# A change to a kernel

A Trainium2 kernel in raw Bass. Each change is traced through the code before it is run; then its result is given, and at the end why.

## The inputs

From the reference program:

~~~python
D_MODEL = 1024
BATCH = 1
SEQ = 512
DEPTH = 2
GRID_W = 64
CTX_LEN = 256
N_MIXERS = 2
GLA_HEADS = 4
GLA_DK = D_MODEL // 2
GLA_DV = D_MODEL
GLA_HEAD_K = GLA_DK // GLA_HEADS
GLA_HEAD_V = GLA_DV // GLA_HEADS
GLA_GATE_RANK = 16
GLA_TAU = 16.0
GLA_CHUNK = 64
LRU_WIDTH = D_MODEL
LRU_BLOCKS = 4
LRU_BLOCK = LRU_WIDTH // LRU_BLOCKS
LRU_C = 8.0
CONV_W = 4
CONV_LEFT = 2
FFN_HIDDEN = -(-8 * D_MODEL // (3 * 256)) * 256
EPS = 1e-6
kernel_name = "hybrid_gla_rglru_prefix_dit"
_drawn_inputs = setup_inputs
def setup_inputs(seed: int = 0) -> dict:
    key = jax.random.key(seed)
    ks = list(jax.random.split(key, 32))
    n_gla = (DEPTH + 1) // 2
    n_lru = DEPTH // 2
    D = D_MODEL
    nrm = lambda k, shape, s: jax.random.normal(k, shape, jnp.float32) * s
    u_a = jax.random.uniform(ks[21], (n_lru, 2, LRU_WIDTH), jnp.float32, 0.9, 0.999)
    s_root = u_a ** (1.0 / LRU_C)
    return {
        'x': nrm(ks[0], (BATCH, SEQ, D), 1.0),
        'c': nrm(ks[1], (BATCH, D), 1.0),
        'ctx': nrm(ks[2], (BATCH, CTX_LEN, D), 1.0),
        'c_ctx': nrm(ks[3], (D,), 1.0),
        'norm_mix_g': 1.0 + nrm(ks[4], (DEPTH, D), 0.1),
        'norm_ffn_g': 1.0 + nrm(ks[5], (DEPTH, D), 0.1),
        'w_mod': nrm(ks[6], (DEPTH, D, 6 * D), D ** -0.5),
        'b_mod': nrm(ks[7], (DEPTH, 6 * D), 0.02),
        'gla_w_in': nrm(ks[8], (n_gla, D, 2 * GLA_DK + 2 * GLA_DV), D ** -0.5),
        'gla_gate_w1': nrm(ks[9], (n_gla, 2, D, GLA_GATE_RANK), D ** -0.5),
        'gla_gate_w2': nrm(ks[10], (n_gla, 2, GLA_GATE_RANK, GLA_DK), GLA_GATE_RANK ** -0.5),
        'gla_gate_b': nrm(ks[11], (n_gla, 2, GLA_DK), 0.5),
        'gla_head_norm_g': 1.0 + nrm(ks[12], (n_gla, GLA_HEAD_V), 0.1),
        'gla_w_out': nrm(ks[13], (n_gla, GLA_DV, D), GLA_DV ** -0.5),
        'lru_w_in': nrm(ks[14], (n_lru, D, 2 * LRU_WIDTH), D ** -0.5),
        'lru_conv_w': nrm(ks[15], (n_lru, CONV_W, LRU_WIDTH), CONV_W ** -0.5),
        'lru_conv_b': nrm(ks[16], (n_lru, LRU_WIDTH), 0.02),
        'lru_gate_a_w': nrm(ks[17], (n_lru, 2, LRU_BLOCKS, LRU_BLOCK, LRU_BLOCK), LRU_BLOCK ** -0.5),
        'lru_gate_a_b': nrm(ks[18], (n_lru, 2, LRU_WIDTH), 0.1),
        'lru_gate_x_w': nrm(ks[19], (n_lru, 2, LRU_BLOCKS, LRU_BLOCK, LRU_BLOCK), LRU_BLOCK ** -0.5),
        'lru_gate_x_b': nrm(ks[20], (n_lru, 2, LRU_WIDTH), 0.1),
        'lru_lambda': jnp.log(s_root) - jnp.log1p(-s_root),
        'lru_w_out': nrm(ks[22], (n_lru, LRU_WIDTH, D), LRU_WIDTH ** -0.5),
        'ffn_w1': nrm(ks[23], (DEPTH, D, FFN_HIDDEN), D ** -0.5),
        'ffn_w3': nrm(ks[24], (DEPTH, D, FFN_HIDDEN), D ** -0.5),
        'ffn_w2': nrm(ks[25], (DEPTH, FFN_HIDDEN, D), FFN_HIDDEN ** -0.5),
        'final_norm_g': 1.0 + nrm(ks[26], (D,), 0.1),
    }
def setup_inputs(seed=0):
    import zlib
    import numpy as np
    out = dict(_drawn_inputs(seed))
    spreads = {}
    factors = {'lru_gate_a_b': 4.921}
    for name, (base, spread) in spreads.items():
        noise = np.random.default_rng([zlib.crc32(name.encode()), seed]).standard_normal(out[name].shape)
        drawn = base * np.exp(spread * noise) if base else spread * noise
        out[name] = __import__('jax').numpy.asarray(drawn.astype(out[name].dtype))
    for name, factor in factors.items():
        out[name] = (out[name] * factor).astype(out[name].dtype)
    return out
~~~

## The kernel

This version passes the check below. Parts that the changes do not touch are left out, as marked.

~~~python
from contextlib import ExitStack, contextmanager
import concourse.bass as bass
from concourse import mybir
P = 128
F32 = mybir.dt.float32
F32R = mybir.dt.float32r
BF16 = mybir.dt.bfloat16
I32 = mybir.dt.int32
ALU = mybir.AluOpType
ACT = mybir.ActivationFunctionType
LAT, CTX = 512, 256
TOK = LAT + CTX
D = 1024
KT = D // P
# ... lines 15 to 25 left out
FFN_PARTS = [(0, 8), (8, 8), (16, 6)]
CONV_W = 4
LRU_C = 8.0
DK_SCALE = float(P) ** -0.5
BOTH = [(0, 0, LAT), (1, LAT, CTX)]
ONLY_LAT = [(0, 0, LAT)]
Q_TURN = 0
Q_STAT = [[4, 58], [0, 0]]
Q_T = 5
Q_HEAD = 6
PER_HEAD = 10
Q_NG = Q_HEAD + HEADS * PER_HEAD
Q_OUT0 = Q_NG + 2 * HEADS
Q_STAT[0][1] = Q_OUT0 + 4
Q_FFN0 = Q_STAT[0][1] + 1
# ... lines 41 to 48 stand in the diff
C_GATE1 = 0
C_HEAD = 1
C_G = C_HEAD + 2 * HEADS
# ... lines 52 to 58 stand in the diff
SEC_FIRST = [1, 0]
SEC_HEAD = 2
V_BMOD, V_NMIX, V_NFFN = 0, 96, 112
V_C, V_GB, V_HN, V_CW, V_CB, V_BA, V_BX, V_LAM, V_END = 0, 16, 24, 26, 58, 66, 82, 98, 114
class Steps:
    def __init__(self, eng, sem):
        self.eng, self.sem, self.base, self.k, self.i, self.per = eng, sem, 0, 0, 0, 0
    def mark(self, ins):
        ins.then_inc(self.sem, 1)
        self.k += 1
    def wait(self):
        self.eng.wait_ge(self.sem, self.base + self.i * self.per + self.k)
    def link(self, ins):
        self.mark(ins)
        self.wait()
    @contextmanager
    def loop(self, n, per):
        self.base, self.k, self.per = self.base + self.k, 0, per
        with self.eng.Fori(0, n) as i:
            self.i = i
            yield i
        assert self.k == per, (self.k, per)
        self.base, self.k, self.i, self.per = self.base + n * per, 0, 0, 0
def build(nc, x, c, ctx_in, c_ctx, norm_mix_g, norm_ffn_g, w_mod, b_mod, gla_w_in, gla_gate_w1, gla_gate_w2,
# ... lines 83 to 85 left out
    with es:
# ... lines 87 to 94 left out
        KB = 1024
        X_AT, A_AT, H_AT = region(24 * KB), region(48 * KB), region(48 * KB)
        W_AT, M_AT, T_AT = region(48 * KB), region(8 * KB), region(24 * KB)
# ... lines 98 to 102 left out
        xres = place("xres", [P, KT, TOK], F32, X_AT)
        a_hi = place("a_hi", [P, KT, TOK], F32R, A_AT)
        a_lo = place("a_lo", [P, KT, TOK], F32R, A_AT + 24 * KB)
        h_hi = place("h_hi", [P, 8, TOK], F32R, H_AT)
        h_lo = place("h_lo", [P, 8, TOK], F32R, H_AT + 24 * KB)
        raw = [place(f"raw{b}", [P, 8, 256], F32, W_AT + 8 * KB * b) for b in range(2)]
        w_hi = [place(f"w_hi{b}", [P, 8, 256], F32R, W_AT + 8 * KB * (2 + b)) for b in range(2)]
# ... lines 110 to 138 left out
        GAP = 2
        UW = LAT + GAP + CTX
        lru_o = place("lru_o", [P, 8, LAT], F32, H_AT)
        lru_y = place("lru_y", [P, 2, LAT], F32, H_AT + 16 * KB)
        gates_r = place("gates_r", [P, 4, 2, TOK], F32, H_AT + 20 * KB)
        U_AT = H_AT + 44 * KB
        u_hi = place("u_hi", [P, 2, TOK], F32R, T_AT)
        u_lo = place("u_lo", [P, 2, TOK], F32R, T_AT + 6 * KB)
        scan_h = [place(f"scan_h{b}", [P, 2, TOK], F32, T_AT + 6 * KB * b) for b in range(2)]
        u_pad = place("u_pad", [P, 2, UW + 4], F32, T_AT + 12 * KB)
# ... lines 149 to 154 stand in the diff
        region(512)
        ident = small("ident", [P, P])
        ones = small("ones", [P, P])
        mask = small("mask", [P, 2, P])
        resets = small("resets", [P, NCH, CHUNK], BF16)
        vec = small("vec", [P, 2, P])
        cs = small("cs", [P, KT, 2])
        mod = small("mod", [P, 2 * 6, KT, 2])
        gain = small("gain", [P, 4, KT, 2])
        decay = small("decay", [P, 2, NCH])
        lru_c = small("lru_c", [P, 2, 16])
# ... lines 166 to 172 left out
        def sem(name):
            return es.enter_context(nc.semaphore(name))
        consts_made, pads_made = sem("consts_made"), sem("pads_made")
        vec_loaded, x_loaded = sem("vec_loaded"), sem("x_loaded")
        first_loaded = [[sem(f"first_loaded{b}_{k}") for k in range(4)] for b in range(2)]
        vec_turned, vec_ready, cs_ready = sem("vec_turned"), sem("vec_ready"), sem("cs_ready")
        raw_loaded = [sem(f"raw_loaded{b}") for b in range(2)]
        hi_ready, lo_ready = sem("hi_ready"), sem("lo_ready")
# ... lines 181 to 187 stand in the diff
        squared, summed, scaled, hi_split, a_ready = (sem("squared"), sem("summed"), sem("scaled"),
                                                      sem("hi_split"), sem("a_ready"))
        z_logged, cum_ready, exps_ready = sem("z_logged"), sem("cum_ready"), sem("exps_ready")
        o_squared, o_summed, rinv_ready, gated = (sem("o_squared"), sem("o_summed"), sem("rinv_ready"),
                                                  sem("gated"))
        hid_ready = sem("hid_ready")
        early_hi, early_split = sem("early_hi"), sem("early_split")
        conv_done, u_ready, sig_done, tanh_done, a_sq, factor, root, scanned, lruc_ready = (
            sem("conv_done"), sem("u_ready"), sem("sig_done"), sem("tanh_done"), sem("a_sq"), sem("factor"),
            sem("root"), sem("scanned"), sem("lruc_ready"))
        u_rounded = sem("u_rounded")
        y_rooted, final_g_loaded, stored = sem("y_rooted"), sem("final_g_loaded"), sem("stored")
        l_exp, l_w = sem("l_exp"), sem("l_w")
# ... lines 201 to 214 left out
        def plus(i, k):
            return (i[0] + k, i[1], i[2]) if isinstance(i, tuple) else i + k
        def par(i):
            return (i[0] if isinstance(i, tuple) else i) % 2
        def wait_done(eng, q):
            eng.wait_ge(duo_done, whole(q) + 1)
        def wait_moved(eng, q):
            eng.wait_ge(duo_moved[par(q)], half(q) + 1)
        def moved(ins, q):
            ins.then_inc(duo_moved[par(q)], 1)
# ... lines 225 to 229 left out
        def _(sp):
            def raw_free(ch):
                if isinstance(ch, tuple) or ch >= 2:
                    sp.wait_ge(lo_ready, whole(ch) - 1)
            def load(ch, first, second):
                raw_free(ch)
                for dst, src in (first, second):
                    sp.dma_start(dst, src).then_inc(raw_loaded[par(ch)], 16)
            def columns(ch, w, col, rows=8):
                r = raw[par(ch)]
                v = w.rearrange("(k p) n -> p k n", p=P)
                m = rows // 2
                load(ch, (r[:, 0:m], v[:, 0:m, bass.ds(col, 256)]), (r[:, m:rows], v[:, m:rows, bass.ds(col, 256)]))
# ... lines 243 to 247 left out
            def mod_section(s, pieces=range(8)):
                mod_pieces(8 * (s - SEC_HEAD), s // 6, (s % 6) * D, pieces)
            def rows(dst, src):
# ... lines 251 to 264 left out
            def first_section(b):
                sec = SEC_FIRST[b]
# ... lines 267 to 307 left out
            def ffn_loads(layer, section):
                ch = C_FFN0 if layer == 0 else C_FFN1
                for part, (first, n) in enumerate(FFN_PARTS):
# ... lines 311 to 316 left out
                    with sp.Fori(begin, n // 2) as i:
                        columns((ch, 2, i), ffn_w1[layer], first * P + 256 * i)
                        columns((ch + 1, 2, i), ffn_w3[layer], first * P + 256 * i)
                    ch += n
                    w2 = ffn_w2[layer, first * P:(first + n) * P]
                    with sp.Fori(0, 2) as i:
                        for b in range(2):
                            columns((ch + b, 2, i), w2, 512 * i + 256 * b, rows=n)
                    ch += 4
# ... lines 326 to 346 stand in the diff
            ffn_loads(1, 11)
            sp.wait_ge(mod_used, 2 + 8 * 10)
            sp.dma_start(final_g[:], final_norm_g.partition_broadcast(P)).then_inc(final_g_loaded, 16)
            y_dram = out[0].rearrange("(t p) n -> t p n", p=P)
            for t in range(4):
                wait_moved(sp, Q_FINAL + t)
                sp.dma_start(y_dram[t], y_rows[t][:]).then_inc(stored, 16)
            sp.wait_ge(stored, 64)
        @block.gpsimd
        def _(pool):
            pool.memset(raw[0][:, :, 0:P], 0.0).then_inc(pads_made, 1)
# ... lines 358 to 373 left out
            pool.memset(mask[CHUNK:P, 1, 0:CHUNK], 0.0).then_inc(consts_made, 1)
            def low(ch, cols=256):
                b = par(ch)
                pool.wait_ge(hi_ready, whole(ch) + 1)
                pool.tensor_tensor(w_lo[b][:, :, 0:cols], raw[b][:, :, 0:cols],
                                   w_hi[b][:, :, 0:cols].bitcast(F32), ALU.subtract).then_inc(lo_ready, 1)
            low(C_GATE1, P)
# ... lines 381 to 387 stand in the diff
                pool.tensor_copy(a_hi[:, m, 0:LAT], lru_o[:, m]).then_inc(early_hi, 1)
                pool.wait_ge(early_hi, m + 1)
                pool.tensor_tensor(a_lo[:, m, 0:LAT], lru_o[:, m], a_hi[:, m, 0:LAT].bitcast(F32),
                                   ALU.subtract).then_inc(early_split, 1)
            with pool.Fori(0, (CHUNKS - C_OUT1 - 2) // 2) as i:
                for b in range(2):
                    low((C_OUT1 + 2 + b, 2, i))
        @block.tensor
        def _(pe):
            def duo_wait(q):
                if isinstance(q, tuple) or q >= 2:
                    pe.wait_ge(duo_moved[par(q)], half(q))
            def chunk_wait(ch):
                pe.wait_ge(hi_ready, whole(ch) + 1)
# ... lines 402 to 404 left out
            def tile_pair(ch, q, parts, act_hi, act_lo, rows=8, ready=None, pieces=None, cols=(0, 1), k0=0,
                          by_row=True):
                chunk_wait(ch)
                duo_wait(q)
                ps, hi, lo = duo(par(q)), w_hi[par(ch)], w_lo[par(ch)]
                by_row = by_row and ready is not None
                order = [(t, k) for k in range(rows) for t in cols] if by_row else [(t, k) for t in cols for k in range(rows)]
                for n_, (t, k) in enumerate(order):
                    if ready is not None and t == cols[0]:
                        ready(k)
                    if pieces is not None and n_ % rows == rows // 2:
                        pieces(n_ // rows)
                    first, last = k == 0, k == rows - 1
                    wh, wl = hi[:, k0 + k, t * P:(t + 1) * P], lo[:, k0 + k, t * P:(t + 1) * P]
                    for part, s, n in parts:
                        begin = first and not (by_row and part == 1 and t != cols[0])
                        pe.matmul(tile_out(ps, t, part, n), wh, act_hi[:, k, s:s + n], start=begin, stop=False,
                                  skip_group_check=True)
                    for part, s, n in parts:
                        pe.matmul(tile_out(ps, t, part, n), wh, act_lo[:, k, s:s + n], start=False, stop=False,
                                  skip_group_check=True)
                    for part, s, n in parts:
                        mm = pe.matmul(tile_out(ps, t, part, n), wl, act_hi[:, k, s:s + n], start=False, stop=last,
                                       skip_group_check=True)
                return mm
            def a_wait(key):
                return lambda k: pe.wait_ge(a_ready, A_READY[key] + k + 1)
            def split_wait(layer):
                def wait(k):
                    if layer == 0:
                        pe.wait_ge(a_ready, A_READY[("out", 0)] + k + 1)
                    elif k < 6:
                        pe.wait_ge(early_split, k + 1)
                    else:
                        pe.wait_ge(a_ready, A_READY[("out", 1)] + k - 5)
                return wait
            def mod_piece(s, p):
                u = plus(p, 8 * (s - SEC_HEAD)) if not isinstance(s, tuple) else (8 * (s[0] - SEC_HEAD) + p, 8, s[2])
                if p in (0, 4) or isinstance(p, tuple) and p[0] in (0, 4):
                    pe.wait_ge(mod_rowed, 2 * whole(s) + (p // 4 if not isinstance(p, tuple) else p[2]))
                    if p == 0 and isinstance(s, tuple):
                        pe.wait_ge(mod_ready, 2)
                pe.wait_ge(mod_loaded[par(p)], 16 * (half(u) + 1))
                at_ = P * (p % 4 if not isinstance(p, tuple) else p[0])
                for k in range(KT):
                    mm = pe.matmul(mod_psum[0:2, at_:at_ + P], cs[:, k], mod_ring[par(p)][:, k], start=k == 0,
                                   stop=k == KT - 1, skip_group_check=True)
                mm.then_inc(mod_used, 1)
            def turn(s, h):
                reg = isinstance(h, tuple)
                pe.wait_ge(mod_rowed, 2 * whole(s) + (h[2] if reg else h) + 1)
                c0 = turn_column(s) + 8 * (h[2] if reg else h)
                for p in range(4):
                    out_ = vec_psum[:, bass.ds(c0 + 2 * p, 2)]
                    mm = pe.matmul(out_, sec_rows[:, p * P:(p + 1) * P], ident[0:2, 0:2], start=True, stop=True,
                                   skip_group_check=True)
                mm.then_inc(mod_turned, 1)
# ... lines 462 to 502 left out
            tile_pair(C_GATE1, Q_T, BOTH, a_hi, a_lo, ready=a_wait(("prep", 0, 0)), cols=(0,)).then_inc(duo_done, 1)
            wait_moved(pe, Q_T)
            with pe.Fori(0, HEADS) as h:
# ... lines 506 to 527 left out
                sec = (SEC_HEAD, 1, h)
# ... lines 529 to 551 left out
                for g, (d, chunks) in enumerate(STATE_GROUPS):
# ... lines 553 to 560 left out
                    if g == 1:
                        wait_moved(pe, plus(q0, 5))
# ... lines 563 to 566 left out
                for g in range(4):
                    wait_moved(pe, plus(q0, 5 + g)) if g >= 2 else None
# ... lines 569 to 587 left out
                mm.then_inc(duo_done, 1)
                turn(sec, 1)
            with pe.Fori(0, 2) as i:
                for b in range(2):
                    rms_sum((Q_NG + 2 * b, 4, i), BOTH, o_sum[b], o_summed, 2 * i + b + 1)
                    tile_pair((C_G + b, 2, i), (Q_NG + 2 * b + 1, 4, i), BOTH, a_hi, a_lo,
                              pieces=lambda p: mod_piece(6, (2 * b + p, 4, i))).then_inc(duo_done, 1)
                turn(6, (0, 1, i))
# ... lines 596 to 604 stand in the diff
                                  ready=split_wait(layer) if b == 0 else None).then_inc(duo_done, 1)
            def ffn(layer, parts):
                ch, q = (C_FFN0, Q_FFN0) if layer == 0 else (C_FFN1, Q_FFN1)
                mod_pair(7 if layer == 0 else 11, 0)
                rms_sum(Q_STAT[layer][1], parts, sqsum, summed, SUMMED[2 * layer + 1])
                turn(7 if layer == 0 else 11, 0)
                mod_pair(7 if layer == 0 else 11, 1)
                turn(7 if layer == 0 else 11, 1)
                hb = 0 if layer == 0 else FT // 2
                for part, (first, n) in enumerate(FFN_PARTS):
                    with pe.Fori(0, n // 2) as i:
                        tile_pair((ch, 2, i), (q, 2, i), parts, a_hi, a_lo,
                                  ready=a_wait(("prep", layer, 1)) if part == 0 else None).then_inc(duo_done, 1)
                        tile_pair((ch + 1, 2, i), (q + 1, 2, i), parts, a_hi, a_lo).then_inc(duo_done, 1)
                    ch, q, hb = ch + n, q + n, hb + n // 2
                    with pe.Fori(0, 2) as i:
                        for b in range(2):
                            rd = (lambda k: pe.wait_ge(hid_ready, hb - n // 2 + k // 2 + 1) if k % 2 == 0 else None)
                            tile_pair((ch + b, 2, i), (q + b, 2, i), parts, h_hi, h_lo, rows=n,
                                      ready=rd if b == 0 else None, by_row=False).then_inc(duo_done, 1)
                    ch, q = ch + 4, q + 4
            def mod_pair(s, half_):
                for p in range(4 * half_, 4 * half_ + 4):
                    mod_piece(s, p)
            project_out(0, BOTH)
            ffn(0, BOTH)
            mod_pair(8, 0)
            rms_sum(Q_STAT[1][0], BOTH, sqsum, summed, SUMMED[2])
# ... lines 633 to 650 stand in the diff
            wait_moved(pe, Q_FINAL - 1)
            for t in range(4):
                q = Q_FINAL + t
                duo_wait(q)
                for f in range(KT):
                    mm = pe.transpose(duo(q)[:, f // 4, (f % 4) * P:(f % 4 + 1) * P], xres[:, f, t * P:(t + 1) * P],
                                      ident[:])
                mm.then_inc(duo_done, 1)
# ... lines 659 to 672 stand in the diff
            def tile_psum(q, t, part):
                ps = duo(par(q))
                return ps[:, t, :] if part == 0 else ps[:, 2, t * CTX:(t + 1) * CTX]
            def square(pair, n, width):
                if not isinstance(pair, tuple) and pair >= 2 or isinstance(pair, tuple) and pair[0] >= 2:
                    act.wait_ge(summed, whole(pair) - 1)
                act.activation(sq[par(pair)][:, :, 0:width], xres[:, bass.ds(2 * whole(n), 2), 0:width], ACT.Square
                               ).then_inc(squared, 1)
            def prep(layer, which, parts):
# ... lines 682 to 684 left out
                for part, s, w in parts:
                    ins = act.activation(rinv[:, s:s + w], tile_psum(q, 0, part), ACT.Sqrt, bias=eps[:, 0:1],
                                         scale=1.0 / D)
                    if part == parts[-1][0]:
                        moved(ins, q)
                sec = 6 * layer + 3 * which
# ... lines 691 to 704 left out
            def row_copy(s, h):
                h = h[2] if isinstance(h, tuple) else h
                act.wait_ge(mod_used, 8 * whole(s) + 4 * h - 10)
                act.wait_ge(mod_turned, 2 * whole(s) + h)
                act.activation(sec_rows[:], mod_psum[0:2, :], ACT.Copy).then_inc(mod_rowed, 1)
# ... lines 710 to 738 left out
            with steps.loop(HEADS, 10) as h:
                q0 = (Q_HEAD, PER_HEAD, h)
                wait_done(act, q0)
                for d in range(2):
                    for part, s, n in BOTH:
                        ins = act.activation(zg[:, d, s:s + n], tile_psum(q0, d, part), ACT.Identity,
                                             bias=vec[:, 1, bass.ds(V_GB + 4 * d + h, 1)])
# ... lines 746 to 792 left out
            for h in range(HEADS):
                q = Q_NG + 2 * h
                wait_done(act, q)
                for part, s, n in BOTH:
                    ins = act.activation(o_rinv[:, h, s:s + n], tile_psum(q, 0, part), ACT.Sqrt,
                                         bias=eps[:, 0:1], scale=1.0 / 256)
# ... lines 799 to 828 left out
            def ffn(layer, parts):
                ch, q = (C_FFN0, Q_FFN0) if layer == 0 else (C_FFN1, Q_FFN1)
                for part, (first, n) in enumerate(FFN_PARTS):
# ... lines 832 to 841 left out
                    last = layer == 1 and part == len(FFN_PARTS) - 1
# ... lines 843 to 847 left out
                    else:
                        with act.Fori(0, 2) as i:
                            for b in range(2):
                                high((ch + 2 + b, 2, i), (q + b, 2, i))
                    ch, q = ch + 4, q + 4
            split_out(0, BOTH)
            row_copy(7, 0)
            prep(0, 1, BOTH)
# ... lines 856 to 912 stand in the diff
            row_copy(11, 0)
            prep(1, 1, ONLY_LAT)
            ffn(1, ONLY_LAT)
            for t in range(4):
                q = Q_FINAL + t
                wait_done(act, q)
                steps.link(act.activation(y_junk[:], duo(q)[:, 0:2, :].rearrange("p b n -> p (b n)"), ACT.Square,
# ... lines 920 to 923 left out
        def _(dve):
            steps = Steps(dve, dve_step)
            def part_psum(q, part):
                ps = duo(par(q))
                return ps[:, 0:2, :] if part == 0 else ps[:, 2, :].rearrange("p (t n) -> p t n", t=2)
            def tile_psum(q, t, part):
                ps = duo(par(q))
                return ps[:, t, :] if part == 0 else ps[:, 2, t * CTX:(t + 1) * CTX]
            def section(s, row):
# ... lines 933 to 935 left out
                dve.tensor_tensor(mod[:, bass.ds(r, 1)].rearrange("p o m v -> p (o m) v"),
                                  ps[:, c0:c0 + 16].rearrange("p (m v) -> p m v", v=2),
                                  vec[:, 0, bass.ds(V_BMOD + 8 * r, 8)].unsqueeze(2).broadcast_to([P, 8, 2]),
                                  ALU.add).then_inc(mod_ready, 1)
            def add_squares(pair, n, width):
                dve.wait_ge(squared, whole(pair) + 1)
                for t in range(2):
                    ins = dve.tensor_tensor(sqsum[:, 0:width], sqsum[:, 0:width], sq[par(pair)][:, t, 0:width], ALU.add)
# ... lines 944 to 949 left out
            def prep(layer, which, parts):
# ... lines 951 to 953 left out
                sec = 6 * layer + 3 * which
# ... lines 955 to 963 left out
                def scale(m):
                    if m >= 2:
                        dve.wait_ge(hi_split, HI_SPLIT[n] + m - 1)
                    for part, s, w in parts:
                        ins = dve.scalar_tensor_tensor(out=normed[m % 2][:, s:s + w], in0=xres[:, m, s:s + w],
# ... lines 969 to 972 left out
                for m in range(KT):
# ... lines 974 to 978 left out
                    for part, s, w in parts:
# ... lines 980 to 984 left out
                        ins = dve.scalar_tensor_tensor(out=dst, in0=src, scalar=mod[:, sec, m, part:part + 1],
# ... lines 986 to 1023 left out
            with steps.loop(HEADS, 30) as h:
# ... lines 1025 to 1063 left out
                for g, (d, chunks) in enumerate(STATE_GROUPS):
                    qu = plus(q0, 5 + g)
                    wait_done(dve, qu)
                    for s, n in enumerate(chunks):
# ... lines 1068 to 1071 left out
                        else:
                            ins = dve.scalar_tensor_tensor(out=states[:, new], in0=states[:, STATE_BEFORE[d][n]],
# ... lines 1074 to 1120 left out
            def residual_loop(q0, layer, place_, parts, pair=None, permuted=False):
                if pair is not None:
                    clear_sum()
                with steps.loop(2, 2 * (2 * len(parts) - 1 + (pair is not None))) as i:
                    for b in range(2):
                        q, tile = (q0 + b, 2, i), 4 * i + 2 * b
                        wait_done(dve, q)
                        for t in range(2):
                            for part, s, w in parts:
# ... lines 1130 to 1135 left out
                                ins = dve.scalar_tensor_tensor(out=xt, in0=src, scalar=g.rearrange("p o n -> p (o n)"),
# ... lines 1137 to 1144 left out
            def ffn(layer, parts):
                q = Q_FFN0 if layer == 0 else Q_FFN1
                width = parts[-1][1] + parts[-1][2]
                for part, (first, n) in enumerate(FFN_PARTS):
                    with steps.loop(n // 2, 2 if len(parts) == 2 else 1) as i:
                        wait_moved(dve, (q, 2, i))
                        wait_done(dve, (q + 1, 2, i))
                        for k, s, w in parts:
                            ins = dve.tensor_tensor(hid[:, :, s:s + w], part_psum(q + 1, k), gate[:, :, s:s + w], ALU.mult)
# ... lines 1154 to 1160 left out
                        dve.tensor_tensor(h_lo[:, bass.ds(2 * i, 2), 0:width], hid[:, :, 0:width], hh.bitcast(F32),
                                          ALU.subtract).then_inc(hid_ready, 1)
# ... lines 1163 to 1166 left out
            project_out(0, BOTH)
            prep(0, 1, BOTH)
            section(7, 7)
            ffn(0, BOTH)
            prep(1, 0, BOTH)
            section(8, 8)
            dve.wait_ge(a_ready, A_READY[("prep", 1, 0)] + KT)
            for lo_, hi_ in ((0, 2), (2 + LAT, 2 + LAT + GAP), (2 + UW, UW + 4)):
# ... lines 1175 to 1238 stand in the diff
            ffn(1, ONLY_LAT)
            dve.wait_ge(final_g_loaded, 16)
            for t in range(4):
                q = Q_FINAL + t
                dve.wait_ge(y_rooted, t + 1)
                steps.link(dve.reciprocal(ysum[:, 2, t:t + 1], ysum[:, 1, t:t + 1]))
                moved(dve.scalar_tensor_tensor(out=y_rows[t][:], in0=duo(q)[:, 0:2, :].rearrange("p b n -> p (b n)"),
                                               scalar=ysum[:, 2, t:t + 1], in1=final_g[:], op0=ALU.mult,
# ... lines 1247 to 1276 left out
~~~

## The check

Each version is built for the chip and then run in the instruction-level simulator with its race detector on. The run must end, and the outputs must be finite and agree with the reference within bounds. A version can fail by a data race, a semaphore race, a deadlock, NaN or inf, wrong values, a read of memory that it has not written, or a refusal by the build. The simulator fills memory that was never written with NaN and refuses most reads of bytes that still belong to an earlier tile.

## Change 1, to the kernel above

~~~diff
--- before.py
+++ after.py
@@ -41,8 +41,9 @@
 FFN_DUOS = sum(n + 4 for _, n in FFN_PARTS)
 Q_STAT[1][0] = Q_FFN0 + FFN_DUOS
 Q_LRU = Q_STAT[1][0] + 1
+BLOCKS = 4
 PER_BLOCK = 6
-Q_OUT1 = Q_LRU + 4 * PER_BLOCK
+Q_OUT1 = Q_LRU + BLOCKS * PER_BLOCK
 Q_STAT[1][1] = Q_OUT1 + 4
 Q_FFN1 = Q_STAT[1][1] + 1
 Q_FINAL = Q_FFN1 + FFN_DUOS
@@ -52,7 +53,7 @@
 C_OUT0 = C_G + 4
 C_FFN0 = C_OUT0 + 4
 C_LRU = C_FFN0 + FFN_DUOS
-C_OUT1 = C_LRU + 12
+C_OUT1 = C_LRU + 4 * BLOCKS
 C_FFN1 = C_OUT1 + 4
 CHUNKS = C_FFN1 + FFN_DUOS
 assert (CHUNKS - 1) % 2 == 0 and (C_OUT1 + 1) % 2 == 0
@@ -149,6 +150,7 @@
         UP_END = T_AT + 12 * KB + 2 * 4 * (UW + 4)
         u_conv = place("u_conv", [P, 2, UW], F32, -(-UP_END // 32) * 32)
         assert UP_END + 32 + 8 * UW <= T_AT + 24 * KB + 1024
+        a_squares = xres[:, 0:6, LAT:TOK]
         final_g = place("final_g", [P, D], F32, M_AT)
         y_rows = [place(f"y_rows{b}", [P, D], F32, T_AT + 4 * KB * b) for b in range(4)]
         y_junk = place("y_junk", [P, D], F32, T_AT + 16 * KB)
@@ -181,7 +183,7 @@
         mod_loaded = [sem(f"mod_loaded{b}") for b in range(2)]
         mod_used, mod_rowed, mod_turned, mod_ready = (sem("mod_used"), sem("mod_rowed"), sem("mod_turned"),
                                                       sem("mod_ready"))
-        gate2_zeroed, gate2_loaded, gates_loaded = sem("gate2_zeroed"), sem("gate2_loaded"), sem("gates_loaded")
+        gate2_zeroed, gate2_loaded = sem("gate2_zeroed"), sem("gate2_loaded")
         duo_done = sem("duo_done")
         duo_moved = [sem(f"duo_moved{b}") for b in range(2)]
         act_step, dve_step = sem("act_step"), sem("dve_step")
@@ -326,21 +328,21 @@
             ffn_loads(0, 7)
             ga = lru_gate_a_w[0].rearrange("d g (k p) j -> d g p k j", p=P)
             gx = lru_gate_x_w[0].rearrange("d g (k p) j -> d g p k j", p=P)
-            for n in range(4):
-                ch = C_LRU + 3 * n
-                columns(ch, lru_w_in[0], D + 256 * n)
-                columns(ch + 1, lru_w_in[0], 256 * n)
+            columns(C_LRU, lru_w_in[0], D)
+            for n in range(BLOCKS):
+                ch = C_LRU + 1 + 4 * n
+                columns(ch, lru_w_in[0], 256 * n)
                 if n == 0:
                     mod_section(8)
-                mod_section(9, (2 * n, 2 * n + 1))
-                raw_free(ch + 2)
-                r = raw[par(ch + 2)]
+                if n < BLOCKS - 1:
+                    ch += 1
+                    columns(ch, lru_w_in[0], D + 256 * (n + 1))
                 for d in range(2):
-                    for m, w in enumerate((ga, gx)):
-                        sp.dma_start(r[:, 4 * d + 2 * m:4 * d + 2 * m + 2], w[d, n]
-                                     ).then_inc((raw_loaded[par(ch + 2)], gates_loaded)[m], 16)
+                    r = raw[par(ch + 1 + d)]
+                    load(ch + 1 + d, (r[:, 0:2], ga[d, n]), (r[:, 2:4], gx[d, n]))
             columns(C_OUT1, lru_w_out[0], 0)
             columns(C_OUT1 + 1, lru_w_out[0], 256)
+            mod_section(9)
             mod_section(10)
             for n in range(2, 4):
                 columns(C_OUT1 + n, lru_w_out[0], 256 * n)
@@ -381,7 +383,7 @@
             with pool.Fori(0, (C_OUT1 + 1) // 2) as i:
                 for b in range(2):
                     low((1 + b, 2, i))
-            pool.wait_ge(duo_done, Q_OUT1 - PER_BLOCK + 2)
+            pool.wait_ge(duo_done, Q_OUT1 - 4)
             for m in range(6):
                 if m % 2 == 0:
                     pool.wait_ge(scanned, m // 2 + 2)
@@ -596,9 +598,10 @@
             def project_out(layer, parts):
                 c0, q0 = (C_OUT0, Q_OUT0) if layer == 0 else (C_OUT1, Q_OUT1)
                 if layer == 1:
-                    for h in range(2):
-                        mod_pair(10, h)
-                        turn(10, h)
+                    for sec in (9, 10):
+                        for h in range(2):
+                            mod_pair(sec, h)
+                            turn(sec, h)
                 with pe.Fori(0, 2) as i:
                     for b in range(2):
                         tile_pair((c0 + b, 2, i), (q0 + b, 2, i), parts, a_hi, a_lo,
@@ -633,18 +636,19 @@
             turn(8, 0)
             mod_pair(8, 1)
             turn(8, 1)
-            with pe.Fori(0, 2) as i:
-                for b in range(2):
-                    q0, ch = (Q_LRU + 6 * b, 12, i), (C_LRU + 3 * b, 6, i)
-                    tile_pair(ch, q0, BOTH, a_hi, a_lo, ready=a_wait(("prep", 1, 0)) if b == 0 else None
+            tile_pair(C_LRU, Q_LRU, BOTH, a_hi, a_lo, ready=a_wait(("prep", 1, 0))).then_inc(duo_done, 1)
+            def lru_block(n, ch, q, last):
+                tile_pair(ch, q, ONLY_LAT, a_hi, a_lo).then_inc(duo_done, 1)
+                if not last:
+                    ch, q = plus(ch, 1), plus(q, 1)
+                    tile_pair(ch, q, BOTH, a_hi, a_lo).then_inc(duo_done, 1)
+                pe.wait_ge(u_ready, n + 1)
+                for gi in range(4):
+                    tile_pair(plus(ch, 1 + gi // 2), plus(q, 1 + gi), BOTH, u_hi, u_lo, rows=2, k0=2 * (gi % 2)
                               ).then_inc(duo_done, 1)
-                    tile_pair(plus(ch, 1), plus(q0, 1), ONLY_LAT, a_hi, a_lo,
-                              pieces=lambda p: mod_piece(9, (2 * b + p, 4, i))).then_inc(duo_done, 1)
-                    pe.wait_ge(u_ready, 2 * i + b + 1)
-                    for gi in range(4):
-                        tile_pair(plus(ch, 2), plus(q0, 2 + gi), BOTH, u_hi, u_lo, rows=2, k0=2 * gi
-                                  ).then_inc(duo_done, 1)
-                turn(9, (0, 1, i))
+            with pe.Fori(0, BLOCKS - 1) as n:
+                lru_block(n, (C_LRU + 1, 4, n), (Q_LRU + 1, PER_BLOCK, n), False)
+            lru_block(BLOCKS - 1, C_OUT1 - 3, Q_OUT1 - 5, True)
             project_out(1, ONLY_LAT)
             ffn(1, ONLY_LAT)
             wait_moved(pe, Q_FINAL - 2)
@@ -659,14 +663,14 @@
         @block.scalar
         def _(act):
             steps = Steps(act, act_step)
-            def high(ch, q_before, cols=256):
+            def high(ch, q_before, cols=256, rows=8):
                 if not isinstance(ch, tuple) and ch >= CHUNKS:
                     return
                 b = par(ch)
                 act.wait_ge(raw_loaded[b], 32 * (half(ch) + 1))
                 if q_before is not None:
                     wait_done(act, q_before)
-                act.activation(w_hi[b][:, :, 0:cols], raw[b][:, :, 0:cols], ACT.Copy).then_inc(hi_ready, 1)
+                act.activation(w_hi[b][:, 0:rows, 0:cols], raw[b][:, 0:rows, 0:cols], ACT.Copy).then_inc(hi_ready, 1)
             def part_psum(q, part):
                 ps = duo(par(q))
                 return ps[:, 0:2, :] if part == 0 else ps[:, 2, :].rearrange("p (t n) -> p t n", t=2)
@@ -856,57 +860,68 @@
             ffn(0, BOTH)
             row_copy(8, 0)
             prep(1, 0, BOTH)
-            with steps.loop(2, 44) as i:
-                for b in range(2):
-                    q0, ch, n = (Q_LRU + 6 * b, 12, i), (C_LRU + 3 * b, 6, i), 2 * i + b
-                    wait_done(act, q0)
-                    steps.mark(act.activation(u_pad[:, :, 2:2 + LAT], part_psum(q0, 0), ACT.Copy))
-                    moved(act.activation(u_pad[:, :, 2 + LAT + GAP:2 + UW], part_psum(q0, 1), ACT.Copy), q0)
-                    act.wait_ge(gates_loaded, 32 * n + 32)
-                    high(plus(ch, 2), q0)
-                    act.wait_ge(conv_done, n + 1)
-                    act.wait_ge(scanned, n + 1)
-                    steps.mark(act.activation(u_hi[:, :, 0:LAT], u_conv[:, :, 0:LAT], ACT.Copy))
-                    act.activation(u_hi[:, :, LAT:TOK], u_conv[:, :, LAT + GAP:UW], ACT.Copy).then_inc(u_rounded, 1)
-                    wait_done(act, plus(q0, 1))
-                    moved(act.activation(lru_y[:], part_psum(plus(q0, 1), 0), ACT.Gelu_apprx_tanh), plus(q0, 1))
-                    high(plus(ch, 3), plus(q0, 1))
-                    if b:
-                        row_copy(9, (0, 1, i))
-                    act.wait_ge(lruc_ready, 1)
-                    for d in range(2):
-                        for g in range(2):
-                            q = plus(q0, 2 + 2 * d + g)
-                            col = (V_BX if g else V_BA) + 8 * d
-                            wait_done(act, q)
-                            for t in range(2):
-                                for part, s, w in BOTH:
-                                    ins = act.activation(gates_r[:, 2 * d + g, t, s:s + w], tile_psum(q, t, part),
-                                                         ACT.Sigmoid, bias=vec[:, 1, bass.ds(col + 2 * n + t, 1)])
-                                    if t == 1 and part == 1:
-                                        moved(ins, q)
-                                    else:
-                                        steps.mark(ins)
-                            if g == 1:
-                                wait_moved(act, plus(q0, 2 + 2 * d))
-                                if d == 0:
-                                    wait_done(act, plus(q0, 5))
-                                for t in range(2):
-                                    steps.mark(act.activation(scan_h[d][:, t], gates_r[:, 2 * d, t], ACT.Tanh,
-                                                              scale=lru_c[:, 0, bass.ds(8 * d + 2 * n + t, 1)]))
-                    high(plus(ch, 4), plus(q0, 5))
-                    steps.wait()
-                    for d in range(2):
+            def block_input(q):
+                wait_done(act, q)
+                steps.mark(act.activation(u_pad[:, :, 2:2 + LAT], part_psum(q, 0), ACT.Copy))
+                moved(act.activation(u_pad[:, :, 2 + LAT + GAP:2 + UW], part_psum(q, 1), ACT.Copy), q)
+            def lru_block(n, ch, q, last):
+                cg = plus(ch, 1 if last else 2)
+                qg = plus(q, 1 if last else 2)
+                if not last:
+                    high(cg, q, rows=4)
+                act.wait_ge(conv_done, n + 1)
+                act.wait_ge(scanned, n + 1)
+                steps.mark(act.activation(u_hi[:, :, 0:LAT], u_conv[:, :, 0:LAT], ACT.Copy))
+                act.activation(u_hi[:, :, LAT:TOK], u_conv[:, :, LAT + GAP:UW], ACT.Copy).then_inc(u_rounded, 1)
+                wait_done(act, q)
+                moved(act.activation(lru_y[:], part_psum(q, 0), ACT.Gelu_apprx_tanh), q)
+                if last:
+                    high(cg + 1, q, rows=4)
+                else:
+                    high(plus(cg, 1), plus(q, 1), rows=4)
+                    block_input(plus(q, 1))
+                for d in range(2):
+                    for g in range(2):
+                        qd = plus(qg, 2 * d + g)
+                        col = (V_BX if g else V_BA) + 8 * d
+                        wait_done(act, qd)
                         for t in range(2):
-                            steps.mark(act.activation(gates_r[:, 2 * d, t], gates_r[:, 2 * d, t], ACT.Exp,
-                                                      scale=lru_c[:, 1, bass.ds(8 * d + 2 * n + t, 1)]))
-                    steps.wait()
-                    for d in range(2):
-                        act.wait_ge(factor, 3 * n + 1 + d)
-                        act.activation(u_conv[:, :, 0:TOK], gates_r[:, 2 * d], ACT.Square).then_inc(a_sq, 1)
-                    for d in range(2):
-                        act.wait_ge(factor, 3 * n + 2 + d)
-                        act.activation(scan_h[d][:], scan_h[d][:], ACT.Sqrt).then_inc(root, 1)
+                            for part, s, w in BOTH:
+                                ins = act.activation(gates_r[:, 2 * d + g, t, s:s + w], tile_psum(qd, t, part),
+                                                     ACT.Sigmoid, bias=vec[:, 1, bass.ds(col + 2 * n + t, 1)])
+                                if t == 1 and part == 1:
+                                    moved(ins, qd)
+                                else:
+                                    steps.mark(ins)
+                    wait_moved(act, plus(qg, 2 * d))
+                    if d == 0:
+                        wait_done(act, plus(qg, 3))
+                    for t in range(2):
+                        steps.mark(act.activation(scan_h[d][:, t], gates_r[:, 2 * d, t], ACT.Tanh,
+                                                  scale=lru_c[:, 0, bass.ds(8 * d + 2 * n + t, 1)]))
+                    high(plus(cg, 2 + d), plus(qg, 1 + 2 * d))
+                steps.wait()
+                for d in range(2):
+                    for t in range(2):
+                        steps.mark(act.activation(gates_r[:, 2 * d, t], gates_r[:, 2 * d, t], ACT.Exp,
+                                                  scale=lru_c[:, 1, bass.ds(8 * d + 2 * n + t, 1)]))
+                steps.wait()
+                if last:
+                    row_copy(9, 0)
+                for d in range(2):
+                    act.wait_ge(factor, 3 * n + 1 + d)
+                    act.activation(a_squares, gates_r[:, 2 * d].rearrange("p t (j n) -> p (t j) n", n=CTX), ACT.Square
+                                   ).then_inc(a_sq, 1)
+                for d in range(2):
+                    act.wait_ge(factor, 3 * n + 2 + d)
+                    act.activation(scan_h[d][:], scan_h[d][:], ACT.Sqrt).then_inc(root, 1)
+            act.wait_ge(lruc_ready, 1)
+            block_input(Q_LRU)
+            high(C_LRU + 2, Q_LRU)
+            with steps.loop(BLOCKS - 1, 22) as n:
+                lru_block(n, (C_LRU + 1, 4, n), (Q_LRU + 1, PER_BLOCK, n), False)
+            lru_block(BLOCKS - 1, C_OUT1 - 3, Q_OUT1 - 5, True)
+            row_copy(9, 1)
             for half_ in range(2):
                 row_copy(10, half_)
             split_out(1, ONLY_LAT)
@@ -1175,64 +1190,72 @@
                 ins = dve.memset(u_pad[:, :, lo_:hi_], 0.0)
             ins.then_inc(scanned, 1)
             dve.wait_ge(scanned, 1)
-            with steps.loop(2, 44) as i:
-                for b in range(2):
-                    q0, n = (Q_LRU + 6 * b, 12, i), 2 * i + b
-                    wait_moved(dve, q0)
-                    for j in range(CONV_W):
-                        for t in range(2):
-                            col = vec[:, 1, bass.ds(V_CW + 8 * j + 2 * n + t, 1)]
-                            if j == 0:
-                                ins = dve.tensor_scalar(u_conv[:, t], u_pad[:, t, 0:UW], col,
-                                                        vec[:, 1, bass.ds(V_CB + 2 * n + t, 1)], ALU.mult, ALU.add)
-                            else:
-                                ins = dve.scalar_tensor_tensor(out=u_conv[:, t], in0=u_pad[:, t, j:j + UW], scalar=col,
-                                                               in1=u_conv[:, t], op0=ALU.mult, op1=ALU.add)
-                            if j == CONV_W - 1 and t == 1:
-                                ins.then_inc(conv_done, 1)
-                            else:
-                                steps.mark(ins)
-                        if j < CONV_W - 1:
-                            steps.wait()
-                    dve.wait_ge(u_rounded, n + 1)
-                    steps.mark(dve.tensor_tensor(u_lo[:, :, 0:LAT], u_conv[:, :, 0:LAT], u_hi[:, :, 0:LAT].bitcast(F32),
-                                                 ALU.subtract))
-                    dve.tensor_tensor(u_lo[:, :, LAT:TOK], u_conv[:, :, LAT + GAP:UW], u_hi[:, :, LAT:TOK].bitcast(F32),
-                                      ALU.subtract).then_inc(u_ready, 1)
-                    for d in range(2):
-                        wait_moved(dve, plus(q0, 3 + 2 * d))
-                        g = gates_r[:, 2 * d + 1]
-                        steps.mark(dve.tensor_tensor(g[:, :, 0:LAT], g[:, :, 0:LAT], u_conv[:, :, 0:LAT], ALU.mult))
-                        ins = dve.tensor_tensor(g[:, :, LAT:TOK], g[:, :, LAT:TOK], u_conv[:, :, LAT + GAP:UW], ALU.mult)
-                        if d == 0:
+            def conv(n, q):
+                wait_moved(dve, q)
+                for j in range(CONV_W):
+                    for t in range(2):
+                        col = vec[:, 1, bass.ds(V_CW + 8 * j + 2 * n + t, 1)]
+                        if j == 0:
+                            ins = dve.tensor_scalar(u_conv[:, t], u_pad[:, t, 0:UW], col,
+                                                    vec[:, 1, bass.ds(V_CB + 2 * n + t, 1)], ALU.mult, ALU.add)
+                        else:
+                            ins = dve.scalar_tensor_tensor(out=u_conv[:, t], in0=u_pad[:, t, j:j + UW], scalar=col,
+                                                           in1=u_conv[:, t], op0=ALU.mult, op1=ALU.add)
+                        if j == CONV_W - 1 and t == 1:
+                            ins.then_inc(conv_done, 1)
+                        else:
                             steps.mark(ins)
-                    ins.then_inc(factor, 1)
-                    for d in range(2):
-                        dve.wait_ge(a_sq, 2 * n + d + 1)
-                        dve.scalar_tensor_tensor(out=scan_h[d][:], in0=u_conv[:, :, 0:TOK], scalar=1.0, in1=scan_h[d][:],
-                                                 op0=ALU.add, op1=ALU.mult).then_inc(factor, 1)
-                    dve.wait_ge(factor, 3 * n + 3)
-                    for d in range(2):
-                        dve.wait_ge(root, 2 * n + d + 1)
-                        g = gates_r[:, 2 * d + 1]
-                        steps.link(dve.tensor_tensor(g, g, scan_h[d][:], ALU.mult))
-                        order_ = slice(None, None, -1) if d else slice(None)
-                        for t in range(2):
-                            a_, b_, o_ = gates_r[:, 2 * d, t], gates_r[:, 2 * d + 1, t], scan_h[d][:, t]
-                            cx = [v[:, LAT:TOK][:, order_] for v in (o_, a_, b_)]
-                            steps.mark(dve.tensor_tensor_scan(*cx, 0.0, ALU.mult, ALU.add))
+                    if j < CONV_W - 1:
                         steps.wait()
-                        for t in range(2):
-                            a_, b_, o_ = gates_r[:, 2 * d, t], gates_r[:, 2 * d + 1, t], scan_h[d][:, t]
-                            lt = [v[:, 0:LAT][:, order_] for v in (o_, a_, b_)]
-                            last = o_[:, LAT:LAT + 1] if d else o_[:, TOK - 1:TOK]
-                            steps.mark(dve.tensor_tensor_scan(*lt, last, ALU.mult, ALU.add))
-                        steps.wait()
-                    steps.link(dve.tensor_tensor(scan_h[0][:, :, 0:LAT], scan_h[0][:, :, 0:LAT], scan_h[1][:, :, 0:LAT],
-                                                 ALU.add))
-                    wait_moved(dve, plus(q0, 1))
-                    dve.tensor_tensor(lru_o[:, bass.ds(2 * n, 2)], scan_h[0][:, :, 0:LAT], lru_y[:], ALU.mult
-                                      ).then_inc(scanned, 1)
+            def lru_block(n, q, last):
+                qg = plus(q, 1 if last else 2)
+                dve.wait_ge(u_rounded, n + 1)
+                steps.mark(dve.tensor_tensor(u_lo[:, :, 0:LAT], u_conv[:, :, 0:LAT], u_hi[:, :, 0:LAT].bitcast(F32),
+                                             ALU.subtract))
+                dve.tensor_tensor(u_lo[:, :, LAT:TOK], u_conv[:, :, LAT + GAP:UW], u_hi[:, :, LAT:TOK].bitcast(F32),
+                                  ALU.subtract).then_inc(u_ready, 1)
+                for d in range(2):
+                    wait_moved(dve, plus(qg, 1 + 2 * d))
+                    g = gates_r[:, 2 * d + 1]
+                    steps.mark(dve.tensor_tensor(g[:, :, 0:LAT], g[:, :, 0:LAT], u_conv[:, :, 0:LAT], ALU.mult))
+                    ins = dve.tensor_tensor(g[:, :, LAT:TOK], g[:, :, LAT:TOK], u_conv[:, :, LAT + GAP:UW], ALU.mult)
+                    if d == 0:
+                        steps.mark(ins)
+                ins.then_inc(factor, 1)
+                if not last:
+                    dve.wait_ge(factor, 3 * n + 1)
+                    conv(n + 1, plus(q, 1))
+                for d in range(2):
+                    dve.wait_ge(a_sq, 2 * n + d + 1)
+                    h = scan_h[d][:].rearrange("p t (j n) -> p (t j) n", n=CTX)
+                    dve.scalar_tensor_tensor(out=h, in0=a_squares, scalar=1.0, in1=h, op0=ALU.add,
+                                             op1=ALU.mult).then_inc(factor, 1)
+                dve.wait_ge(factor, 3 * n + 3)
+                for d in range(2):
+                    dve.wait_ge(root, 2 * n + d + 1)
+                    g = gates_r[:, 2 * d + 1]
+                    steps.link(dve.tensor_tensor(g, g, scan_h[d][:], ALU.mult))
+                    order_ = slice(None, None, -1) if d else slice(None)
+                    for t in range(2):
+                        a_, b_, o_ = gates_r[:, 2 * d, t], gates_r[:, 2 * d + 1, t], scan_h[d][:, t]
+                        cx = [v[:, LAT:TOK][:, order_] for v in (o_, a_, b_)]
+                        steps.mark(dve.tensor_tensor_scan(*cx, 0.0, ALU.mult, ALU.add))
+                    steps.wait()
+                    for t in range(2):
+                        a_, b_, o_ = gates_r[:, 2 * d, t], gates_r[:, 2 * d + 1, t], scan_h[d][:, t]
+                        lt = [v[:, 0:LAT][:, order_] for v in (o_, a_, b_)]
+                        last_ = o_[:, LAT:LAT + 1] if d else o_[:, TOK - 1:TOK]
+                        steps.mark(dve.tensor_tensor_scan(*lt, last_, ALU.mult, ALU.add))
+                    steps.wait()
+                steps.link(dve.tensor_tensor(scan_h[0][:, :, 0:LAT], scan_h[0][:, :, 0:LAT], scan_h[1][:, :, 0:LAT],
+                                             ALU.add))
+                wait_moved(dve, q)
+                dve.tensor_tensor(lru_o[:, bass.ds(2 * n, 2)], scan_h[0][:, :, 0:LAT], lru_y[:], ALU.mult
+                                  ).then_inc(scanned, 1)
+            conv(0, Q_LRU)
+            with steps.loop(BLOCKS - 1, 22) as n:
+                lru_block(n, (Q_LRU + 1, PER_BLOCK, n), False)
+            lru_block(BLOCKS - 1, Q_OUT1 - 5, True)
             project_out(1, ONLY_LAT)
             prep(1, 1, ONLY_LAT)
             section(11, 11)
~~~

### Trace

1. Hunks, in order.
 - Constants: `BLOCKS = 4`, `Q_OUT1 = Q_LRU + 24` as before, `C_OUT1 = C_LRU + 16` (was 12).
 - `a_squares` names `xres[:, 0:6, LAT:TOK]`; `gates_loaded` goes.
 - SP: new chunk order (u0; then per block y, next u, two gate chunks), gate loads through `load`, section 9 after `C_OUT1 + 1`.
 - Pool: wait is `Q_OUT1 - 4`.
 - PE: sections 9 and 10 in `project_out`; `lru_block` as a loop of 3 plus a last call.
 - ACT: `high(rows=)`, `block_input`, `lru_block`, squares to `a_squares`, `row_copy(9, ...)` moved.
 - DVE: `conv(n + 1)` inside block n, products from `a_squares`.

2. Chunk numbers. C_G=9, C_OUT0=13, C_FFN0=17, FFN_DUOS=34, C_LRU=51, C_OUT1=67, C_FFN1=71, CHUNKS=105. Both parity asserts hold. SP: 51; n=0: 52, 53, gates 54, 55; n=2: 60, 61, 62, 63; n=3: `ch` stays 64, gates 65, 66. Total 16. PE block n uses 52+4n, 53+4n, then `plus(ch, 1 + gi // 2)` with ch advanced: 54, 55. Last: C_OUT1-3=64, gates 65, 66. All agree.

3. Duo numbers. Q_LRU=94, Q_OUT1=118. u0=94; block 0: y 95, u 96, gates 97-100; block 2: 107, 108, 109-112; last: y 113, gates 114-117. ACT `qg` is q+2 (97), or q+1 when last (114). DVE `wait_moved(1 + 2 * d)` past qg gives 98 and 100. Strides 6 and 4 are even, so `par` of a tuple is constant.

4. Does `high` keep chunk order, given that `hi_ready` is a count? The FFN tail issues `(ch + 2 + b, 2, i)`, reaching 51 and 52. Then 53 after duo 94. Block 0: 54 after y 95 (used 52), 55 after u 96 (used 53), 56 after duo 98 (last user of 54), 57 after duo 100. Block 2 ends with 64 and 65. Last block skips `high(cg)`, does 66 after y 113, then 67 and 68. Each overwritten w_hi slot has had its PE reader finish, and the order is unbroken.

5. Gate chunks fill raw rows 0:4, while `low` subtracts all 8 rows. Is anything unwritten read? Rows 4:8 of raw, and of w_hi where `rows=4` skips them, keep older full-chunk data. PE reads rows `k0 + k` = 0..3 with `2 * (gi % 2)`: ga at 0:2, gx at 2:4, matching g=0 and g=1. Chunk 65 takes a full-row `high`; its raw tail is old but written. `load` posts two increments of 16, so `32 * (half + 1)` is met only by both transfers; the removed semaphore is not needed.

6. Duo recycling. PE gate 97 needs y 95 moved: ACT moves it after u_hi. Gate 98 needs u 96 moved: `block_input` precedes the gates. Before `wait_done(plus(qg, 3))`, ACT has moved 97 and 98 and issued the `high` for 55, so PE can finish 99 and 100. No cycle.

7. u_pad and u_conv. ACT refills u_pad in block n after `conv_done >= n + 1`, so conv n has read it. DVE overwrites u_conv in `conv(n + 1)` after `factor >= 3 * n + 1`, behind all four gate products and u_lo; ACT's reads are covered by `u_rounded >= n + 1`. The Trainium skill says the VectorE and ScalarE queues are strict FIFO, and earlier readings finish by the later counted one. The next u_hi copy awaits conv_done. The pad columns 0:2, 514:516, 772:774 are disjoint from 2:514 and 516:772.

8. Is context xres still live in a_squares? `prep(1, 0, BOTH)` on DVE is the last context reader, before factor 1, which ACT awaits. Later work is `ONLY_LAT`, and the final transpose reads columns below 512. Single buffer: d=1 square waits factor 3n+2, meaning the d=0 product is done; next block d=0 waits 3(n+1)+1, past the d=1 product. Middle trip n=1: factor 4, 5, 6; a_sq 3, 4. Shapes: [P,2,768] splits to [P,6,256], t stride 768 = 3·256, so it merges and matches [P,6,256]. Everything is fp32 SBUF, legal for both engines.

9. scan_h aliases u_hi/u_lo. u_hi of block n waits `scanned >= n + 1`, the end of block n-1, which also frees gates_r and lru_y. Tanh waits all four gate duos, covering both halves.

10. Step counts. ACT: u_hi 1, input 1, sigmoids 12, tanh 4, exp 4 = 22. DVE: u_lo 1, products 3, conv 7, scans 10, sum 1 = 22. Both match `loop(3, 22)`. The marks before the loop move into base; the last block runs with i=0 and per=0.

11. Could `row_copy(9, 0)` inside ACT's last block hang, ahead of the squares? It needs mod_used 62 and mod_turned 18. PE finishes gate 117, then mod pieces 0..3 need only ring loads and mod_rowed 18. SP reaches section 9 after loading 67 and 68, which need lows 65 and 66, already possible. PE then waits mod_rowed 19, given by this copy. `row_copy(9, 1)` needs mod_turned 19 and mod_used 66, then PE's section 10 piece 0 needs mod_rowed 20. DVE advances once ACT has passed `row_copy(9, 0)`: its `a_sq` and root waits depend on ACT's increments alone. DVE's `section(9)` lines are left out; it is absent from the old loop, and turn(9, 1) already stood after the last old block.

12. Pool: `Q_OUT1 - 4` = 114, the same number as before, is y 113 done, the last a_hi reader. Loop of (67+1)/2 = 34 trips lows 1..68; the rest is (105-67-2)/2 = 18 trips, 69..104. `scanned >= m // 2 + 2` still means block m//2 finished.

13. `lruc_ready` is now awaited before duo 94 is moved. DVE's printed lines from section 8 to the conv do not produce it, so nothing after `block_input` on DVE is its visible source; the producer itself is left out.

14. Forecast: no fault found. The riskiest new access is ACT's square over the context part of xres, closed by `act.wait_ge(factor, 3 * n + 1 + d)`; next is the early conv, closed by `dve.wait_ge(factor, 3 * n + 1)`. Residual doubt lies in unprinted modulation and lruc lines.

Verdict before the run: it passes the check (chance of passing: 88 in 100).

### Result

The version passed the check.

## Why change 1 passed

A near version deadlocked:

~~~text
DeadlockException: Deadlock detected!
simulate(): machine quiescent with 8 timeline(s) still parked — deadlock:
  Core 0: ACT waits for PE, PE waits for ACT.
  The program has branches, so an instruction said to be still to come may never run.
  Core 0: ACT is stuck at I-8562 (FusedRegOps, just before kernel.py:900): duo_done (Sem127) is 99 and must be >= 101. PE I-3812 (Matmult, kernel.py:429) adds 1 on each pass of its loop, and PE is stuck in that loop at I-3981; 29 more instructions would add to it.
[cut]
~~~

From that version to this one:

~~~diff
--- before.py
+++ after.py
@@ -918,4 +918,5 @@
             act.wait_ge(lruc_ready, 1)
             block_input(Q_LRU)
+            high(C_LRU + 2, Q_LRU)
             with steps.loop(BLOCKS - 1, 22) as n:
                 lru_block(n, (C_LRU + 1, 4, n), (Q_LRU + 1, PER_BLOCK, n), False)
~~~

The easiest place to break is the order of chunks on ACT, because `hi_ready` counts `high` calls and does not name chunks. PE and Pool accept chunk ch at `hi_ready` >= ch + 1. The new order puts both y 52 and the next u 53 ahead of the first gate chunk, so ACT must round 53 before the loop. `high(C_LRU + 2, Q_LRU)` does this, once duo 94 has finished with chunk 51 in the same slot.

Without that line the count is 53 after chunk 52. `high` for 54 makes it 54, which lets PE run `tile_pair` on 53 although nobody rounded that chunk. `high` for 55 makes it 55 and admits chunk 54, so gate duos 97 and 98 run and `duo_done` reaches 99. Gate duo 99 needs chunk 55, so count 56. The next increment is `high(plus(cg, 2 + d), ...)`, behind `wait_done(act, plus(qg, 3))`, which asks for duo 100, so 101. ACT and PE wait on each other, exactly the message's 99 against 101. The rule comes from the code: a counter used as a chunk number needs one increment per chunk, in order. In the passing version `high` covers 51 to 68 without a gap, so 56 is reached before that wait.

On a chip. No chip run of this version is shown, and a pass in the simulator leaves that open.

The trace in hindsight. The forecast was right. Step 4 decided it: it lists 53 "after duo 94" and finds the order unbroken, and the near run deadlocks when just that call is missing. Step 6 then names the same `wait_done(plus(qg, 3))` and shows what must precede it. Step 13 leaves the producer of `lruc_ready` to left-out lines, and step 11 leaves DVE's `section(9)` there; the pass settles both for the simulator, as it does the reuse of the context columns of `xres` in step 8.

To carry over. When a change reorders chunks that share one counting semaphore, list every producer call and every consumer's threshold in order, the prologue before the loop included. One missing call shifts all later counts, admits a stale buffer and can end in a deadlock several steps on.
